# A change to a kernel

A Trainium2 kernel in Tile. Each change is traced through the code before it is run; then its result is given, and at the end why.

## The inputs

From the reference program:

~~~python
D_MODEL = 1024
BATCH = 1
SEQ = 512
DEPTH = 1
CTX_LEN = 256
GRID_W = 64
N_HEADS = 16
N_KV_HEADS = 4
GROUP = N_HEADS // N_KV_HEADS
HEAD_DIM = D_MODEL // N_HEADS
ATTN_WIDTH = N_HEADS * HEAD_DIM
KV_WIDTH = N_KV_HEADS * HEAD_DIM
WINDOW = 128
Q_BLOCK = 128
ROPE_BASE = 10000.0
CONV_WIDTH = D_MODEL
CONV_SIZE = 3
N_EXPERTS = 16
EXPERT_FF = D_MODEL
CAPACITY_FACTOR = 2
N_MOD = 6
IN_WIDTH = ATTN_WIDTH + 2 * KV_WIDTH + 3 * CONV_WIDTH + 2 * D_MODEL
EPS = 1e-6
NEG_INF = -1e30
CHUNK = 64
EXPAND = 2
E_A = EXPAND * D_MODEL // 2
E_B = EXPAND * D_MODEL // 2
A_GROUPS = 8
A_BLOCK = 128
B_GROUPS = 8
CONV_WIDTH_2 = 31
PLE_DIM = 256
NORM_EPS = 1e-6
LN_EPS = 1e-5
N_IN = 3 * E_A + 3 * E_B + 2 * D_MODEL
SPLIT_IDX = [E_A, 2 * E_A, 3 * E_A, 3 * E_A + E_B, 3 * E_A + 2 * E_B,
             3 * E_A + 3 * E_B, 3 * E_A + 3 * E_B + D_MODEL]
_drawn_inputs = setup_inputs
def setup_inputs(seed=0):
    out = dict(first_inputs(seed))
    for name, value in second_inputs(seed + 1).items():
        if name != "x":
            out[name + "_2"] = value
    return out
def setup_inputs(seed=0):
    import zlib
    import numpy as np
    out = dict(_drawn_inputs(seed))
    spreads = {}
    factors = {'ctx': 4.488,
     'b_mod': 2.902,
     'norm1_g': 6.328,
     'attn_sink': 8.0,
     'norm2_g': 28.949,
     'final_norm_g': 2.942,
     'b_in_2': 5.691,
     'a_ln_g_2': 22.746,
     'a_ln_b_2': 56.334,
     'a_bs_2': 8.874,
     'b_conv_b_2': 8.0,
     'b_gn_g_2': 16.178,
     'b_gn_b_2': 43.548,
     'ple_norm_g_2': 38.319,
     'c_ctx': 2.89}
    for name, (base, spread) in spreads.items():
        noise = np.random.default_rng([zlib.crc32(name.encode()), seed]).standard_normal(out[name].shape)
        drawn = base * np.exp(spread * noise) if base else spread * noise
        out[name] = jnp.asarray(drawn.astype(out[name].dtype))
    for name, factor in factors.items():
        out[name] = (out[name] * factor).astype(out[name].dtype)
    return out
~~~

## The kernel

This version passes the check below. Parts that the changes do not touch are left out, as marked.

~~~python
from contextlib import ExitStack
import numpy as np
import concourse.bass as bass
import concourse.tile as tile
from concourse import mybir
from concourse._compat import with_exitstack
F32 = mybir.dt.float32
F32R = mybir.dt.float32r
BF16 = mybir.dt.bfloat16
AF = mybir.ActivationFunctionType
OP = mybir.AluOpType
PSUM = bass.MemoryType.PSUM
T, D, L, HD, NE, CAP = 512, 1024, 256, 64, 16, 64
KT = D // 128
NT = T // 128
NEG = -1e30
def _layout(*parts):
    out, off = {}, 0
    for name, n in parts:
# ... lines 20 to 49 left out
def tile_two_blocks(ctx: ExitStack, tc: tile.TileContext, a, out, dbg=None):
# ... lines 51 to 54 left out
    cp = ctx.enter_context(tc.tile_pool(name="cp", bufs=1))
    bp = ctx.enter_context(tc.tile_pool(name="bp", bufs=10))
    wp = ctx.enter_context(tc.tile_pool(name="wp", bufs=2))
    def big(name, shape, dt=F32):
        return bp.tile([128] + shape, dt, name=name, tag="B")
    def flat(name):
        v = a[name]
        if len(v.shape) > 1:
            names = " ".join(f"d{i}" for i in range(len(v.shape)))
            v = v.rearrange(f"{names} -> ({names})")
        return v
    def rows(name):
        v = flat(name)
        return v.rearrange("(r p) -> r p", p=128), v.shape[0] // 128
# ... lines 69 to 75 left out
    ep = pe_.enter_context(tc.tile_pool(name="ep", bufs=6))
    pa = ExitStack()
    psA = pa.enter_context(tc.tile_pool(name="psA", bufs=6, space=PSUM))
    cur = {"ps": psA}
    def bank(name="pb", shape=(512,), dt=F32):
        return cur["ps"].tile([128] + list(shape), dt, name=name, tag="b")
    def bank2(name="s2"):
        return cur["ps"].tile([128, 1024], F32, name=name, tag="s2", bufs=1)
# ... lines 84 to 90 left out
    vc = ep.tile([16, 128], F32, name="vc", tag="vc", bufs=1)
# ... lines 92 to 94 left out
    xb = [big(f"x{i}", [2, D]) for i in range(2)]
    cb = big("ctx", [2, D])
# ... lines 97 to 102 left out
    col, used = {}, []
    vt_ = big("vrows", [4, 128])
    vt = [vt_[:, i] for i in range(4)]
    loads = []
    for gi, g in enumerate(groups):
        r = 0
        for n in g:
            v, k = rows(n)
            loads.append((vt[gi][r:r + k], v))
            col[n] = (gi, r)
            r += k
        used.append(r)
    cw_rows, _ = rows("b_conv_w_2")
    c1 = 128 - used[1]
    loads += [(vt[1][used[1]:128], cw_rows[0:c1]), (vt[2], cw_rows[c1:c1 + 128]),
# ... lines 118 to 121 left out
    def mod_load(n):
        ws = []
        for half in range(2):
            w = ep.tile([128, 4, 512], F32, name="wm", tag="wm")
            SP.dma_start(out=w, in_=w_mod[half * 512:half * 512 + 512, n * 512:n * 512 + 512]
                         .rearrange("(k p) n -> p k n", p=128))
            ws.append(w)
# ... lines 129 to 131 left out
    cols = [cp.tile([128, 128], F32, name=f"cols{gi}") for gi in range(4)]
    def column(name, i, n=1):
        gi, r = col[name]
        return cols[gi][:, r + i:r + i + n]
    def ctap(tap, ct):
        r = tap * 8 + ct
        gi, r = (1, used[1] + r) if r < c1 else ((2, r - c1) if r < c1 + 128 else (3, r - c1 - 128))
        return cols[gi][:, r:r + 1]
    def brows(tag, name, off=0, n=D, q=None):
        t_ = gp.tile([128, n], F32, name=tag + name, tag=tag)
        (q or POOL).dma_start(out=t_, in_=brow(name, off, n))
        return t_
    mhalf = cp.tile([128, 1], F32, name="mhalf")
    DVE.memset(mhalf, -0.5)
    def power(dst):
        POOL.tensor_tensor(dst, dst, mhalf.to_broadcast(list(dst.shape)), op=OP.pow)
# ... lines 148 to 150 left out
    class Weights:
        def __init__(self, specs, allocs=None):
            self.allocs = {} if allocs is None else allocs
            self.specs, self.raw, self.parts = specs, {}, {}
            self.nd = self.ns = 0
        def load(self, upto):
            while self.nd <= min(upto, len(self.specs) - 1):
                w, c0 = self.specs[self.nd][:2]
                k = w.shape[0] // 128
                raw = wp.tile([128, k, 256], F32, name="wr", tag="wr")
# ... lines 161 to 163 left out
        def begin(self):
            while True:
# ... lines 166 to 169 left out
                raw = self.raw.pop(i)
                if kind != "raw":
                    break
                self.parts[i] = raw
            sh = list(raw.shape[1:])
# ... lines 175 to 179 left out
            self.parts[i] = (hi, lo)
            self.load(i + 2)
            return raw, hi, lo
        def steps(self, i, n=4):
            if i < self.ns or i >= len(self.specs):
                return []
            st = []
            def step(j):
                if not st:
                    st.extend(self.begin())
                raw, hi, lo = st
                k = raw.shape[1] // n
                ks = slice(k * j, k * j + k)
                ACT.activation(hi[:, ks], raw[:, ks], AF.Copy)
                DVE.tensor_sub(lo[:, ks], raw[:, ks], hi[:, ks].bitcast(F32))
            return [lambda j=j: step(j) for j in range(n)]
        def split(self, upto):
            while self.ns <= min(upto, len(self.specs) - 1):
                for f in self.steps(self.ns):
                    f()
        def get(self, i):
            if i not in self.parts and self.specs[i][2:] == ("raw",):
# ... lines 202 to 204 left out
                return self.raw.pop(i)
            self.split(i)
            return self.parts.pop(i)
    class Split:
        def __init__(self, name, n, alloc=None, k=KT):
            alloc = alloc or big
# ... lines 211 to 223 left out
        PE.matmul(ps, ah, bl, start=False, stop=False)
        PE.matmul(ps, al, bh, start=False, stop=last)
    def gemm_ct(ps, w, m, xs, nk=KT):
        wh, wl = w
        ms = slice(m * 128, m * 128 + 128)
        for k in range(nk):
            mm3(ps, wh[:, k, ms], wl[:, k, ms], xs.hi(k), xs.lo(k), k == 0, k == nk - 1)
            yield
    def gemm_tc(ps, w, t, xs, nk=KT):
        wh, wl = w
        ts = slice(t * 128, t * 128 + 128)
        for k in range(nk):
            mm3(ps, xs.hi(k, ts), xs.lo(k, ts), wh[:, k], wl[:, k], k == 0, k == nk - 1)
            if k % 2:
                yield
    def run(gen):
        for _ in gen:
            pass
    RATE = 1.75
    class Filler:
        def __init__(self):
            self.q, self.late, self.acc = [], [], 0.0
        def add(self, gen):
            self.q.append(gen)
        def defer(self, steps, fn):
            self.late.append([steps, fn])
        def tick(self):
            for e in self.late:
                e[0] -= 1
            due = [e for e in self.late if e[0] <= 0]
            self.late = [e for e in self.late if e[0] > 0]
            for e in due:
                e[1]()
        def fill(self, n):
            while n > 0 and self.q:
                try:
                    next(self.q[0])
                    n -= 1
                    self.tick()
                except StopIteration:
                    self.q.pop(0)
        def share(self, rate):
            self.acc += rate
            n = int(self.acc)
            self.acc -= n
            self.fill(n)
        def flush(self):
            while self.late:
                self.late.pop(0)[1]()
        def drain(self):
            self.fill(1e9)
        def run(self, gen):
            for _ in gen:
                self.tick()
    F = Filler()
    p_ = bank()
    PE.transpose(p_[:, :16], vc, ident[:16, :16])
    sT = cp.tile([128, KT, 32], F32, name="sT")
    DVE.memset(sT, 0.0)
    ACT.activation(sT[:, :, 0:2], p_[:, :16].rearrange("p (i k) -> p k i", i=2), AF.Silu)
    modc = cp.tile([128, 48, 2], F32, name="modc")
    def put_cols(gi, n=128):
        p_ = bank()
        PE.transpose(p_[:, :n], vt[gi][:n], ident[:n, :n])
        ACT.activation(cols[gi][:, :n], p_[:, :n], AF.Copy)
    def mod_rows4(n, ws):
        p_ = bank()
        for half in range(2):
            for j in range(4):
                PE.matmul(p_[32 * j:32 * j + 32], sT[:, half * 4 + j, :], ws[half][:, j, :], start=(half == 0),
                          stop=(half == 1), tile_position=(0, 32 * j))
        mr = ep.tile([128, 512], F32, name="mr", tag="mr", bufs=2)
        ACT.activation(mr, p_, AF.Copy)
        return mr
    def mod_cols(n, mr):
        p_ = bank()
        for j in range(4):
            PE.matmul(p_[:, 2 * j:2 * j + 2], mr[:, j * 128:j * 128 + 128], C("sel"), start=True, stop=True)
        DVE.tensor_add(modc[:, 4 * n:4 * n + 4, :], p_[:, 0:8].rearrange("p (a b) -> p a b", b=2),
                       column("b_mod", 4 * n, 4)[:, :, None].to_broadcast([128, 4, 2]))
    ss = cp.tile([128, 6], F32, name="ss")
    rs = cp.tile([128, 6], F32, name="rs")
    xt = [big(f"xt{i}", [4, 512]) for i in range(2)]
    ct_ = big("ctxT", [8, 256])
    def src6(t):
        return xb[t // 2][:, t % 2] if t < 4 else cb[:, t - 4]
    for t0 in (0, 2, 4):
        for t in (t0, t0 + 1):
            ACT.activation(bank2("junk"), src6(t), AF.Square, accum_out=ss[:, t:t + 1])
        rstd(rs[:, t0:t0 + 2], ss[:, t0:t0 + 2], D, 1e-6)
        for t in (t0, t0 + 1):
            DVE.tensor_scalar(src6(t), src6(t), rs[:, t:t + 1], None, op0=OP.mult)
    w_in, w_pa1, w_pc1, w_o1 = a["w_in"][0], a["w_proj_attn"][0], a["w_proj_conv"][0], a["w_out"][0]
    specs = [(w_in, 1024), (w_in, 1280), (w_in, 0)]
    mods = [(w_mod, 2048 + 256 * i, "raw") for i in range(16)]
    specs.append(mods.pop(0))
    for g in range(4):
        part = [(w_in, 256 * (g + 1))] if g < 3 else []
        part += [(w_in, 1536 + 256 * g), (w_in, 3584 + 256 * g), (w_in, 2560 + 256 * g)]
        for p_ in part:
            specs.append(p_)
            if mods:
                specs.append(mods.pop(0))
    for j in range(4):
        specs += [(w_in, 4608 + 256 * j), (w_pa1, 256 * j), (w_in, 5632 + 256 * j), (w_pc1, 256 * j)]
    specs += [(w_o1, 0), (w_o1, 256, "b2"), (w_o1, 512), (w_o1, 768, "b2")]
    wallocs = {}
    W = Weights(specs, wallocs)
    ci = [0]
    def nextw():
        i = ci[0]
        ci[0] += 1
        return i, W.get(i)
    W.load(1)
    mws[1] = mod_load(1)
    mws[3] = mod_load(3)
    for d_, v in loads[2:]:
        SP.dma_start(out=d_, in_=v)
    cst2 = cp.tile([128, CL["cmask"].start - nc0], F32, name="cst2", tag="cst2")
    SP.dma_start(out=cst2, in_=a["consts"][:, nc0:CL["cmask"].start])
    sink = cp.tile([128, 16], F32, name="sink")
    SP.dma_start(out=sink, in_=brow("attn_sink", 0, 16))
    wr_ = cp.tile([128, KT, 16], F32, name="wr_")
    SP.dma_start(out=wr_, in_=a["w_router"][0].rearrange("(k p) e -> p k e", p=128))
    identr = cp.tile([128, 128], F32R, name="identr")
    DVE.tensor_copy(identr, ident)
    put_cols(0, 56)
    def xT(k):
        p_ = bank()
        for i in range(4):
            PE.transpose(p_[:, i * 128:i * 128 + 128], src6(i)[:, k * 128:k * 128 + 128], ident)
        if k % 2:
            ACT.activation(xt[k // 4][:, k % 4], p_, AF.Copy)
        else:
            DVE.tensor_copy(xt[k // 4][:, k % 4], p_)
    def cT(k):
        p_ = bank("pb", (2, 256))
        for j in range(2):
            for i in range(2):
                PE.transpose(p_[:, j, i * 128:i * 128 + 128],
                             src6(4 + i)[:, (k + j) * 128:(k + j) * 128 + 128], ident)
        ACT.activation(ct_[:, k:k + 2], p_, AF.Copy)
    for k in range(4):
        xT(k)
    mr = mod_rows4(0, mws[0])
# ... lines 369 to 376 stand in the diff
    mod_cols(2, mr)
    ga1 = cp.tile([128, 8, 2], F32, name="ga1")
    hc = Split("hc", 256)
    hx = Split("hx", 512)
    def gain1(k0):
        ks = slice(k0, k0 + 4)
        DVE.tensor_scalar(ga1[:, ks], modc[:, 8 + k0:12 + k0, :], 1.0, None, op0=OP.add)
        DVE.tensor_mul(ga1[:, ks], ga1[:, ks], column("norm1_g", k0, 4)[:, :, None].to_broadcast([128, 4, 2]))
    full = big("full", [4, 512])
    def modulated(dst, t_, k, i):
        sc, sh = ga1[:, k, i:i + 1], modc[:, k, i:i + 1]
        l = full[:, k % 4, 0:t_.shape[-1]]
        ACT.activation(dst.hi(k), t_, AF.Identity, bias=sh, scale=sc)
        DVE.tensor_scalar(l, t_, sc, sh, op0=OP.mult, op1=OP.add)
        DVE.tensor_sub(dst.lo(k), l, dst.hi(k).bitcast(F32))
    zer = ep.tile([1, 512], BF16, name="zer", tag="zer", bufs=1)
    DVE.memset(zer, 0.0)
    kvc = bank2("kvc")
    kacc, vacc = [bank("ka") for _ in range(2)], [bank("va") for _ in range(2)]
    for p_ in (*kacc, kvc[:, 0:512], *vacc, kvc[:, 512:1024]):
        PE.matmul(p_, zer[:, 0:128], zer, start=True, stop=False)
    kacc.append(kvc[:, 0:512])
    vacc.append(kvc[:, 512:1024])
    def kv_mm(acc, w, k):
        for part, t0, src in ((2, 0, hc), (0, 0, hx), (1, 2, hx)):
            for j in range(2):
                ts = slice((t0 + j) * 128, (t0 + j) * 128 + 128)
                ps = acc[part][:, 256 * j:256 * j + 256]
                for xh, wz in ((src.hi, 0), (src.hi, 1), (src.lo, 0)):
                    PE.matmul(ps, xh(k, ts), w[wz][:, k], start=False, stop=(k == KT - 1 and j == 1 and xh == src.lo))
    def both(k):
        modulated(hc, ct_[:, k], k, 1)
# ... lines 409 to 436 stand in the diff
    def rope(ps, t0):
        r = sp.tile([128, 2, 4, 64], F32, name="rope", tag="rope", bufs=1)
        s = sp.tile([128, 2, 4, 64], F32, name="ropes", tag="ropes", bufs=1)
        pv = ps.rearrange("p t (h d) -> p t h d", d=64)
        cs = C("cos").rearrange("p (t d) -> p t d", d=64)[:, t0:t0 + 2, None, :].to_broadcast([128, 2, 4, 64])
        DVE.tensor_mul(r, pv, cs)
        sn = C("sin").rearrange("p (t h z f) -> p t h z f", h=2, z=2, f=16)
        p5 = ps.rearrange("p t (q h z f) -> p t q h z f", h=2, z=2, f=16)
        s5 = s.rearrange("p t q (h z f) -> p t q h z f", h=2, z=2, f=16)
        for j in range(2):
            for h in range(2):
                DVE.tensor_mul(s5[:, j, :, h], p5[:, j, :, h, ::-1, :],
                               sn[:, t0 + j, None, h].to_broadcast([128, 4, 2, 16]))
        DVE.tensor_add(r, r, s)
        return r
    kT = [kv.tile([128, 2, 768], F32R, name=f"kT{g}", tag=f"kT{g}") for g in range(4)]
    V = kv.tile([128, 6, 256], F32, name="V", tag="V")
    def k_post(part):
        pk = kacc[part].rearrange("p (t c) -> p t c", t=2)
        kst = big("kst", [2, 4, 2, 2, 64], F32R)
        if part == 2:
            kr = sp.tile([128, 2, 4, 64], F32, name="rope", tag="rope", bufs=1)
            DVE.tensor_copy(kr, pk.rearrange("p t (h d) -> p t h d", d=64))
        else:
            kr = rope(pk, 2 * part)
        for j in range(2):
            ACT.activation(kst[:, j, :, 0, 0, :], kr[:, j], AF.Copy)
            DVE.tensor_copy(kst[:, j, :, 0, 1, :], kst[:, j, :, 0, 0, :].bitcast(F32))
            DVE.tensor_sub(kst[:, j, :, 1, 0, :], kr[:, j], kst[:, j, :, 0, 0, :].bitcast(F32))
            DVE.tensor_copy(kst[:, j, :, 1, 1, :], kst[:, j, :, 1, 0, :].bitcast(F32))
        return kst
    def k_T(part, kst):
        for g in range(4):
            p_ = bank("pT", (2, 2, 128), F32R)
            for j in range(2):
                for z in range(2):
                    PE.transpose(p_[:, z, j, :], kst[:, j, g, z].rearrange("p a d -> p (a d)"), identr)
            dst = kT[g][:, :, part * 256:part * 256 + 256].rearrange("p z (j q) -> p z j q", j=2)
            if g % 2:
                DVE.tensor_copy(dst, p_.bitcast(F32))
            else:
# ... lines 478 to 495 stand in the diff
    yT = [big(f"yT{i}", [4, 512]) for i in range(2)]
    qTs = {}
    qdone = [-1]
    def ahead(nxt, step):
        if nxt and step in (6, 8, 10, 12):
            nxt.pop(0)()
    def q_group(g):
        i, w = nextw()
        nxt = W.steps(i + 1)
        qT = big("qT", [4, 512], F32R)
        qTs[g] = qT
        def q_T(tp, qst):
            for hp in range(2):
                p_ = bank("pT", (2, 2, 128), F32R)
                for hh in range(2):
                    for j in range(2):
                        PE.transpose(p_[:, hh, j, :], qst[:, j, 2 * hp + hh].rearrange("p a d -> p (a d)"), identr)
                dst = qT[:, 2 * hp:2 * hp + 2, tp * 256:tp * 256 + 256].rearrange("p i (j q) -> p i j q", j=2)
                ACT.activation(dst, p_.bitcast(F32), AF.Copy)
            if tp:
                qdone[0] = g
        for tp in range(2):
            pq = bank("pq", (2, 256))
            for j in range(2):
                for s, _ in enumerate(gemm_tc(pq[:, j], w, 2 * tp + j, hx)):
                    ahead(nxt, 8 * tp + 4 * j + s)
                    yield
            qr = rope(pq, 2 * tp)
            qst = sp.tile([128, 2, 4, 2, 64], F32R, name="qst", tag="qst", bufs=1)
            ACT.activation(qst[:, :, :, 0, :], qr, AF.Copy)
            DVE.tensor_sub(qst[:, :, :, 1, :], qr, qst[:, :, :, 0, :].bitcast(F32))
            F.defer(9, lambda tp=tp, qst=qst: q_T(tp, qst))
    def ct_chunk(xs, post, hooks=None):
        i, w = nextw()
        nxt = W.steps(i + 1)
        hooks = hooks or {}
        for m in range(2):
            p_ = bank()
            for s, _ in enumerate(gemm_ct(p_, w, m, xs)):
                ahead(nxt, 8 * m + s)
                for h in hooks.get(8 * m + s, ()):
                    h()
                yield
            post(m, p_)
    def mod256(n, pool):
        i, w = nextw()
        p_ = bank("pb", (256,))
        for k in range(KT):
            j = k % 4
            PE.matmul(p_[32 * j:32 * j + 32], sT[:, k, :], w[:, k], start=(k < 4), stop=(k >= 4),
                      tile_position=(0, 32 * j))
        mr = pool.tile([128, 256], F32, name="mr", tag="mr", bufs=1)
        ACT.activation(mr, p_, AF.Copy)
        def rest():
            p_ = bank("pb", (256,))
            c = 16 + 2 * n
            for j in range(2):
                PE.matmul(p_[:, 2 * j:2 * j + 2], mr[:, j * 128:j * 128 + 128], C("sel"), start=True, stop=True)
            DVE.tensor_add(modc[:, c:c + 2, :], p_[:, 0:4].rearrange("p (a b) -> p a b", b=2),
                           column("b_mod", c, 2)[:, :, None].to_broadcast([128, 2, 2]))
        F.defer(7, rest)
        yield
        yield
    def conv_posts(j):
        zt = []
        def post_u(m, p_):
            if not m:
                zt.append(sp.tile([128, 2, 514], F32, name="zs", tag="zs", bufs=1))
                DVE.memset(zt[0][:, :, 0:1], 0.0)
                DVE.memset(zt[0][:, :, 513:514], 0.0)
            zs = zt[0]
            ACT.activation(zs[:, m, 1:513], p_, AF.Copy)
        def post_c(m, p_):
            zs = zt[0]
            ct = 2 * j + m
            y = yT[ct // 4][:, ct % 4]
            DVE.tensor_mul(zs[:, m, 1:513], p_, zs[:, m, 1:513])
            DVE.tensor_scalar(y, zs[:, m, 0:512], column("conv_w", ct), None, op0=OP.mult)
            for tap in (1, 2):
                DVE.scalar_tensor_tensor(y, zs[:, m, tap:tap + 512], column("conv_w", 8 * tap + ct), y,
                                         op0=OP.mult, op1=OP.add)
        def post_b(m, p_):
            y = yT[(2 * j + m) // 4][:, (2 * j + m) % 4]
            DVE.tensor_mul(y, p_, y)
        return post_u, post_c, post_b
    class Block:
        def __init__(self, g, b):
            self.g, self.b = g, b
            self.kb = kb = [t for t in (b - 1, b, b + 1) if 0 <= t < NT]
            self.nl = nl = len(kb) * 128
            self.n = n = nl + 256
            if b == NT - 1:
                self.lo, self.co, self.s0, self.mask = 256, 0, 0, C("mask")[:, 0:512]
                self.keys = [4, 5] + kb
            else:
                self.lo, self.co, self.s0 = 512 - nl, 512, 512 - nl
                self.mask = C("mask")[:, 896 - n:]
                self.keys = kb + [4, 5]
            self.P = []
        def scores(self, i):
            g, kb, nl, n, lo, co = self.g, self.kb, self.nl, self.n, self.lo, self.co
            if not i:
                self.m4 = sp.tile([128, 4], F32, name="m4", tag="m4")
                self.sm = sp.tile([128, 4], F32, name="sm", tag="sm")
            m4, sm = self.m4, self.sm
            s2 = bank2()
            q = qTs[g][:, i, self.b * 128:self.b * 128 + 128]
            for z in range(2):
                PE.matmul(s2[:, lo:lo + nl], q, kT[g][:, z, kb[0] * 128:kb[0] * 128 + nl], start=(z == 0),
                          stop=(z == 1))
            for z in range(2):
                PE.matmul(s2[:, co:co + 256], q, kT[g][:, z, 512:768], start=(z == 0), stop=(z == 1))
            p_ = sp.tile([128, 640], F32, name="P", tag="P", bufs=8)
            self.P.append(p_)
            DVE.tensor_tensor_reduce(p_[:, :n], s2[:, self.s0:self.s0 + n], self.mask, 1.0,
                                     sink8[:, 4 * g + i:4 * g + i + 1], op0=OP.add, op1=OP.max,
                                     accum_out=m4[:, i:i + 1])
            DVE.tensor_scalar(m4[:, i:i + 1], m4[:, i:i + 1], -0.125, None, op0=OP.mult)
            ACT.activation(p_[:, :n], p_[:, :n], AF.Exp, bias=m4[:, i:i + 1], scale=0.125, accum_out=sm[:, i:i + 1])
        def normalize(self):
            g, sm = self.g, self.sm
            e4 = sp.tile([128, 4], F32, name="e4", tag="e4")
            DVE.tensor_add(e4, sink[:, 4 * g:4 * g + 4], self.m4)
            ACT.activation(e4, e4, AF.Exp)
            DVE.tensor_add(sm, sm, e4)
            DVE.reciprocal(sm, sm)
            for i in range(4):
                DVE.tensor_scalar(self.P[i][:, :self.n], self.P[i][:, :self.n], sm[:, i:i + 1], None, op0=OP.mult)
        def values(self):
            g, b, nk = self.g, self.b, self.n // 128
            po = None
            pt = None
            for kk in range(nk + 1):
                last = pt
                if kk < nk:
                    p_ = bank("pT", (4, 128))
                    for i in range(4):
                        PE.transpose(p_[:, i, :], self.P[i][:, kk * 128:kk * 128 + 128], ident)
                    pt = sp.tile([128, 2, 2, 128], F32, name="PT", tag="PT", bufs=2)
                    ACT.activation(pt, p_.rearrange("p (i h) q -> p i h q", h=2), AF.Copy)
                yield
                if kk:
                    po = po or bank("po", (2, 128))
                    vi = self.keys[kk - 1]
                    for h in range(2):
                        PE.matmul(po[64 * h:64 * h + 64], V[:, vi, g * 64:g * 64 + 64], last[:, :, h, :],
                                  start=(kk == 1), stop=(kk == nk), tile_position=(0, 64 * h))
            ACT.activation(oT[g // 2][:, 2 * (g % 2):2 * (g % 2) + 2, b * 128:b * 128 + 128], po, AF.Copy)
    def order():
        n = 1
        yield mod256(0, sp)
        for g in range(4):
            if g < 3:
                yield q_group(g + 1)
                yield mod256(n, sp)
                n += 1
            for post in conv_posts(g):
                yield ct_chunk(hx, post)
                if n < 16:
# ... lines 655 to 662 stand in the diff
    blocks = [Block(g, b) for g in range(4) for b in range(4)] + [None]
    old = None
    for n, new in enumerate(blocks):
        vals = old.values() if old else iter(())
        if new:
            while qdone[0] < new.g:
                F.fill(1)
        for i in range(5):
            if new and i < 4:
                new.scores(i)
            F.share(RATE)
            if new and i == 3:
                new.normalize()
            next(vals, None)
            F.share(RATE)
        for _ in vals:
            pass
        old = new
    F.drain()
    F.flush()
    pa.close()
    kvp.close()
    gp = ctx.enter_context(tc.tile_pool(name="gp", bufs=1, reuse_waits="tile"))
    pq2 = ExitStack()
    bp2 = pq2.enter_context(tc.tile_pool(name="bp2", bufs=6, reuse_waits="tile"))
    tp = pq2.enter_context(tc.tile_pool(name="tp", bufs=4, reuse_waits="tile"))
    pb = ExitStack()
    cur["ps"] = pb.enter_context(tc.tile_pool(name="psB", bufs=8, space=PSUM, reuse_waits="tile"))
    def big2(name, shape, dt=F32):
        return bp2.tile([128] + shape, dt, name=name, tag="B2")
    def tmp(name="t", shape=(512,), dt=F32):
        return tp.tile([128] + list(shape), dt, name=name, tag="t")
    one = gp.tile([128, 128], F32, name="one")
    DVE.memset(one, 1.0)
    def spread(dst, cols_, tmp_):
        for n in range(2):
            d_ = tmp_()
            DVE.tensor_mul(d_.rearrange("p (a b) -> p a b", b=128), ident[:, None, :].to_broadcast([128, 4, 128]),
                           cols_[:, 4 * n:4 * n + 4, None].to_broadcast([128, 4, 128]))
            p_ = bank()
            PE.matmul(p_, one, d_, start=True, stop=True)
            ACT.activation(dst[:, n * 512:n * 512 + 512], p_, AF.Copy)
    def gate_rows(tag, c):
        g_ = gp.tile([128, D], F32, name=tag, tag=tag)
        spread(g_, modc[:, c:c + 8, 0], tmp)
        return g_
    os_ = Split("os", 512, big2)
    ys_ = Split("ys", 512)
    mg_ = []
    def bigm(name, shape, dt):
        mg_.append(0)
        return (big2 if len(mg_) in (1, 3) else big)(name, shape, dt)
    mg = Split("mg", 512, bigm)
    wallocs["b2"] = lambda sh: (big2("wbh", sh, F32R), big2("wbl", sh, F32R))
    puts = [(lambda k=k: os_.put(k, oT[k // 4][:, k % 4])) for k in range(KT)]
    puts += [(lambda k=k: ys_.put(k, yT[k // 4][:, k % 4])) for k in range(KT)]
    grow = []
    for j in range(4):
        sg = {}
        def gate(m, p_):
            sg[m] = tmp("sg")
            ACT.activation(sg[m], p_, AF.Sigmoid)
        def proj_a(m, p_):
            DVE.tensor_mul(sg[m], p_, sg[m])
            sg[m + 2] = sg[m]
        def proj_c(m, p_):
            DVE.tensor_mul(sg[m], p_, sg[m])
            DVE.tensor_add(sg[m], sg[m], sg[m + 2])
            mg.put(2 * j + m, sg[m])
        for q, (xs, post) in enumerate(((hx, gate), (os_, proj_a), (hx, gate), (ys_, proj_c))):
            hooks = {}
            if j == 0 and q == 0:
                hooks = {3 + k: [puts[k]] for k in range(8)}
            if j == 0 and q == 2:
                hooks = {3 + k: [puts[8 + k]] for k in range(8)}
            if q == 0 and j in (1, 2):
                hooks = {4: [lambda: grow.append(gate_rows("g1b" if j == 1 else "g2b", 16 if j == 1 else 40))]}
            if j == 3 and q == 3:
                i0 = ci[0] + 1
                hooks = {14: [lambda: W.split(i0 + 1)]}
            run(ct_chunk(xs, post, hooks))
    g1b, g2b = grow
    xr = [big(f"xr{i}", [2, D]) for i in range(2)]
    W.load(len(specs) - 2)
# ... lines 747 to 763 left out
    xn = [big(f"xn{z}", [NT, D], BF16) for z in range(3)]
# ... lines 765 to 771 left out
    def small(name, n):
        return cp.tile([128, n], F32, name=name, tag=name, bufs=2)
# ... lines 774 to 777 left out
    def half_T(t, n):
# ... lines 779 to 782 left out
        xTs[t] = tmp("xT", (4, 128))
# ... lines 784 to 825 left out
    def eload(tags):
        for tag in tags.split():
            i = len(etiles)
            if i < len(elist):
                w, e, q = elist[i]
                t_ = epools[tag].tile([128, 2, D], F32, name="ew", tag=tag)
                SP.dma_start(out=t_, in_=wmats[w][e][256 * q:256 * q + 256].rearrange("(k p) n -> p k n", p=128))
                etiles.append((t_, tag))
    def gemm_x1(t, n, ws, hooks):
        p_ = None
        st = 0
        cut = t == NT - 1 and n
        for c in range(2):
            p_ = bank() if cut or not c else p_
            for _ in gemm_tc(p_[:, c * 256:c * 256 + 256], ws[c], t, mg):
                for h in hooks.get(st, ()):
                    h()
                st += 1
# ... lines 844 to 848 left out
    for n in range(2):
        ws = [nextw()[1], nextw()[1]]
        for t in range(NT):
            hooks = {}
            if last:
                lt, ln = last
                hooks = {3: [lambda: half_T(lt, ln)], 5: [lambda: half_mm(lt, ln)]}
                if n and t:
                    hooks[5].append(lambda: xparts1(lt))
# ... lines 858 to 860 left out
            else:
                hooks = {0: [lambda: W.split(ci[0])], 3: [router_prep]}
            if n == 0 and t == 1:
                hooks[1] = [lambda: W.split(ci[0] + 1), lambda: eload("B B B wr wr B2 B2 wh wl wh wl B2 B2 B2 B2")]
# ... lines 865 to 875 left out
    psC = pc.enter_context(tc.tile_pool(name="psC", bufs=2, space=PSUM, reuse_waits="tile"))
    cur["ps"] = psC
    def bank3(name):
        return psC.tile([128, 2, 512], F32, name=name, tag="s2", bufs=3)
# ... lines 880 to 890 left out
    G = big("G", [NT, NE, 64], BF16)
# ... lines 892 to 905 left out
    xe = big("xe", [2, KT, 128])
# ... lines 907 to 933 left out
    def slots_T(i):
        if not i:
            GT.extend(big(f"GT{i}", [4, 512], F32R) for i in range(2))
# ... lines 937 to 970 left out
    for p in range(8):
# ... lines 972 to 1014 left out
        if p == 7:
            rows2 = big("rows2", [2, D])
            spread(rows2[:, 1], column("b_in_2", 8, 8), tmp)
            DVE.tensor_mul(rows2[:, 0], fng, fng)
        py = bank3("py")
        pair_gemm(py, i0 + 16, lambda k, e: hb[:, 1, k * 128 + 64 * e:k * 128 + 64 * e + 64], side)
        ybuf[p] = big("yb", [2, D], F32R)
# ... lines 1022 to 1029 left out
    cv = ctx.enter_context(tc.tile_pool(name="cv", bufs=9, reuse_waits="tile"))
    bp3 = ctx.enter_context(tc.tile_pool(name="bp3", bufs=4, reuse_waits="tile"))
    tq = ctx.enter_context(tc.tile_pool(name="tq", bufs=3, reuse_waits="tile"))
    cur["ps"] = ctx.enter_context(tc.tile_pool(name="psD", bufs=8, space=PSUM, reuse_waits="tile"))
    def big3(name, shape, dt=F32):
        return bp3.tile([128] + shape, dt, name=name, tag="B3")
    def tm(name="t", shape=(512,)):
        return tq.tile([128] + list(shape), F32, name=name, tag="t")
# ... lines 1038 to 1052 left out
    W = Weights(specs, {"mx": lambda sh: (big3("wxh", sh, F32R), big("wxl", sh, F32R))})
# ... lines 1054 to 1058 left out
    W.load(1)
# ... lines 1060 to 1071 left out
    st = gp.tile([128, NT, 4, 6], F32, name="st")
    mv = cp.tile([128, NT, 2], F32, name="mv")
    v = [big(f"v{i}", [2, D]) for i in range(2)]
    def v_chunk(j):
        i, w = nextw()
        nxt = W.steps(i + 1)
        for tp_ in range(2):
            p_ = bank("pv", (2, 256))
            for jj in range(2):
                for s, _ in enumerate(gemm_tc(p_[:, jj], w, 2 * tp_ + jj, h2)):
# ... lines 1082 to 1086 left out
            for jj in range(2):
                DVE.bn_stats(st[:, 2 * tp_ + jj, j], v[tp_][:, jj, 256 * j:256 * j + 256])
# ... lines 1089 to 1108 left out
    dp = ctx.enter_context(tc.tile_pool(name="dp", bufs=1, space=bass.MemoryType.DRAM))
    pw_d = dp.tile([128, NT, D], F32, name="pw_d")
    psp = big("psp", [2, NT, 256], F32R)
    wph = big("wph", [2, D], F32R)
    pTp = big("pTp", [2, 2, 512], F32R)
    wpo = big("wpo", [2, D], F32R)
# ... lines 1115 to 1135 left out
    ws0 = W.steps(0)
    gv = v_chunk(0)
    def vsteps(n):
        for _ in range(n):
# ... lines 1140 to 1157 left out
    ws0.pop(0)()
    ws0.pop(0)()
# ... lines 1160 to 1162 left out
    ws0.pop(0)()
    ws0.pop(0)()
# ... lines 1165 to 1189 left out
    def bg(n):
        while n > 0 and BG:
            BG.pop(0)()
            n -= 1
    bgf = [0.0]
    def run_bg(gen, rate):
        for _ in gen:
# ... lines 1197 to 1206 left out
        def f():
            if k == 0:
                co[ct] = cv.tile([128, 512], F32, name="co", tag="cv")
                DVE.tensor_scalar(co[ct], cin[ct][:, 0:512], ctap(0, ct), column("b_conv_b_2", ct), op0=OP.mult,
                                  op1=OP.add)
            else:
                DVE.scalar_tensor_tensor(co[ct], cin[ct][:, k:k + 512], ctap(k, ct), co[ct], op0=OP.mult, op1=OP.add)
# ... lines 1214 to 1222 left out
    def gn_var(ct):
        PE.matmul(pvar[:32], strip[:, 31 - ct:63 - ct], sqs.pop(ct), start=(ct == 0), stop=(ct == 7))
    def conv_bg(ct):
        for k in range(31):
            BG.append(conv_tap(ct, k))
            if ct and k == 6:
                BG.append(lambda: gn_center(ct - 1))
            if ct and k == 10:
                BG.append(lambda: gn_var(ct - 1))
# ... lines 1232 to 1249 left out
    for t in range(NT):
        DVE.bn_aggr(mv[:, t], st[:, t].rearrange("p a b -> p (a b)"))
# ... lines 1252 to 1256 left out
    def mix(names):
        n = [0]
        def f(name, shape, dt=F32):
            n[0] += 1
            return (big3 if names[n[0] - 1] else big)(name, shape, dt)
# ... lines 1262 to 1264 left out
    for j in range(4):
# ... lines 1266 to 1268 left out
        def mixed(m):
# ... lines 1270 to 1274 left out
            t_ = tm()
            tv = t_.rearrange("p (n i) -> p n i", n=4)
            DVE.scalar_tensor_tensor(tv, pm, column("a_ln_g_2", ct),
                                     wsT[:, 1, ct][:, None, :].to_broadcast([128, 4, 128]), op0=OP.mult, op1=OP.add)
            DVE.tensor_mul(u_, u_, t_)
        def post_z(m, p_):
            ct = 2 * j + m
            t_ = tm()
            ACT.activation(t_, p_, AF.Silu, bias=column("b_in_2", (ZA0 // 128) + ct))
            DVE.tensor_mul(t_, t_, ug[:, ct % 4])
            ya.put(ct, t_)
        run_bg(ct_chunk(h2, post_u), 0.55)
        run_bg(ct_chunk(h2, post_z, {3: [lambda: mixed(0)], 6: [lambda: mixed(1)]}), 0.55)
    ma = [big(f"ma{i}", [4, 512]) for i in range(2)]
# ... lines 1289 to 1313 left out
    for j in range(4):
# ... lines 1315 to 1320 left out
        def post_zb(m, p_):
            ct = 2 * j + m
            t_ = tm()
            ACT.activation(t_, p_, AF.Silu, bias=column("b_in_2", (ZB0 // 128) + ct))
            if j == 0:
                hn(m)
            DVE.tensor_mul(t_, t_, co[ct])
            yb.put(ct, t_)
# ... lines 1329 to 1354 left out
    def take2():
        i0 = ci[0]
        ci[0] += 2
        ws = [W.get(i0), W.get(i0 + 1)]
        W.load(i0 + 3)
        return ws
    x3r = {}
    def norm3(t):
# ... lines 1363 to 1365 left out
        x3r[t] = [cv.tile([128, 512], F32, name="x3r", tag="cv") for _ in range(2)]
# ... lines 1367 to 1379 left out
    def walk(gen, hooks):
        st, p_ = 0, None
        for p_ in gen:
            for h in hooks.get(st, ()):
                h()
            st += 1
        return p_
    ws = take2()
    for t in range(NT):
        post_x3(t, 0, walk(gemm_n(m2, 0, t, ws), {1: [lambda: W.split(ci[0] + 1)]} if t == 1 else {}))
    ws = take2()
    for t in range(NT):
        hooks = {}
        if t == 1:
            hooks[1] = [lambda: W.split(ci[0])]
# ... lines 1395 to 1401 left out
    pwt = [big(f"pw{i}", [2, D]) for i in range(2)]
# ... lines 1403 to 1407 left out
    def post_x4(t, n, p_):
        t_ = tm()
        ACT.activation(t_, p_, AF.Sigmoid)
        DVE.tensor_mul(t_, pwt[t // 2][:, t % 2, half(n)], t_)
        DVE.tensor_add(xrow(t, half(n)), t_, xrow(t, half(n)))
# ... lines 1413 to 1421 left out
    for t in range(NT):
# ... lines 1423 to 1425 left out
        if t == 1:
            hooks[2] = [lambda: put_x3(3)]
            hooks[4] = [lambda: W.split(ci[0])]
        if t == 2:
            hooks[4] = [lambda: W.split(ci[0] + 1)]
# ... lines 1431 to 1440 left out
def kernel(**inputs):
# ... lines 1442 to 1446 left out
    aps = {n: nc.dram_tensor(n, v.shape, mybir.dt.from_np(v.dtype), kind="ExternalInput").ap()
# ... lines 1448 to 1453 left out
~~~

## The check

Each version is built for the chip and then run in the instruction-level simulator with its race detector on. The run must end, and the outputs must be finite and agree with the reference within bounds. A version can fail by a data race, a semaphore race, a deadlock, NaN or inf, wrong values, a read of memory that it has not written, or a refusal by the build. The simulator fills memory that was never written with NaN and refuses most reads of bytes that still belong to an earlier tile. Tile gives a tile its slot at its first write; tiles of one tag take their slots in the order in which the code first writes them, while other ready work may be reordered; a deadlock over slots is found when the kernel is built.

## Change 1, to the kernel above

~~~diff
--- before.py
+++ after.py
@@ -369,8 +369,6 @@
     cT(0)
     cT(2)
     mod_cols(0, mr)
-    for k in range(4, 8):
-        xT(k)
     mr = mod_rows4(2, mws[2])
     cT(4)
     cT(6)
@@ -409,28 +407,39 @@
         modulated(hx, xt[k // 4][:, k % 4], k, 0)
     st = W.steps(0)
     st.pop(0)()
+    wk = W.parts[0]
+    gain1(0)
+    both(0)
+    kv_mm(kacc, wk, 0)
     st.pop(0)()
-    st += W.steps(1)
-    gain1(0)
-    for k in range(4):
-        both(k)
-    for i in (2, 2, 0, 0, 0, 0):
-        st.pop(i)()
-    _, wk = nextw()
-    _, wv = nextw()
-    for k in range(4):
-        kv_mm(kacc, wk, k)
+    xT(4)
+    both(1)
+    st1 = W.steps(1)
+    st1.pop(0)()
+    wv = W.parts[1]
+    xT(5)
+    kv_mm(kacc, wk, 1)
+    kv_mm(vacc, wv, 0)
+    both(2)
+    st1.pop(0)()
+    xT(6)
+    kv_mm(kacc, wk, 2)
+    kv_mm(vacc, wv, 1)
+    both(3)
+    xT(7)
+    for f in st + st1:
+        f()
     mr = mod_rows4(1, mws[1])
-    kv_mm(vacc, wv, 0)
+    kv_mm(kacc, wk, 3)
     mod_cols(1, mr)
-    kv_mm(vacc, wv, 1)
+    kv_mm(vacc, wv, 2)
     mr = mod_rows4(3, mws[3])
-    kv_mm(vacc, wv, 2)
+    kv_mm(vacc, wv, 3)
     mod_cols(3, mr)
     gain1(4)
     for k in range(4, 8):
         both(k)
-    kv_mm(vacc, wv, 3)
+    nextw(), nextw()
     pe_.close()
     kv = kvp.enter_context(tc.tile_pool(name="kv", bufs=1, reuse_waits="tile"))
     sp = pa.enter_context(tc.tile_pool(name="spA", bufs=2, reuse_waits="tile"))
@@ -478,18 +487,19 @@
                 ACT.activation(dst, p_.bitcast(F32), AF.Copy)
     for k in range(4, 8):
         kv_mm(kacc, wk, k)
-    kst = [k_post(2)]
+        if k == 4:
+            kv_mm(vacc, wv, k)
     W.split(2)
-    for k in range(4, 8):
+    kst = [k_post(2), k_post(0)]
+    for k in range(5, 8):
         kv_mm(vacc, wv, k)
-    kst.append(k_post(0))
     for part in (2, 0, 1):
         ACT.activation(V[:, 2 * part:2 * part + 2, :], vacc[part], AF.Copy)
-    k_T(2, kst[0])
     kst.append(k_post(1))
     W.load(3)
-    for gi in range(4):
-        put_cols(gi, 128 if gi else used[0])
+    def columns():
+        for gi in range(4):
+            put_cols(gi, 128 if gi else used[0])
     sink8 = cp.tile([128, 16], F32, name="sink8")
     DVE.tensor_scalar(sink8, sink, 8.0, None, op0=OP.mult)
     oT = [big(f"oT{i}", [4, 512]) for i in range(2)]
@@ -655,8 +665,10 @@
                     yield mod256(n, sp)
                 n += 1
     todo = list(order())
-    F.defer(3, lambda: k_T(0, kst[1]))
-    F.defer(10, lambda: k_T(1, kst[2]))
+    F.defer(2, lambda: k_T(2, kst[0]))
+    F.defer(4, columns)
+    F.defer(7, lambda: k_T(0, kst[1]))
+    F.defer(11, lambda: k_T(1, kst[2]))
     F.run(q_group(0))
     for it in todo:
         F.add(it)
~~~

### Trace

1. Hunks in diff order.
 - H1 drops `for k in range(4, 8): xT(k)` from before `mod_rows4(2, ...)`. It touches `xt[1]` (tag "B", 10 slots), `x0`/`x1`, and banks of tag "b" (6).
 - H2 rewrites the first half of the K/V projection: `W.parts[0]` and `W.parts[1]` are read directly, the steps of weights 0 and 1 are interleaved with `both`, `kv_mm` and `xT(4..7)`, and `nextw(), nextw()` moves to the end.
 - H3 runs `kv_mm(vacc, wv, 4)` inside the kacc loop and k = 5..7 after `k_post(2), k_post(0)`. The direct `k_T(2, kst[0])` goes, and `put_cols` becomes the closure `columns`.
 - H4 defers `k_T(2)`, `columns`, `k_T(0)` and `k_T(1)` by 2, 4, 7 and 11 ticks.

2. Is `W.parts[0]` set when read? `steps(0)` returns four closures. The first calls `begin()`, which does `self.parts[i] = (hi, lo)`, and it runs at `st.pop(0)()` before `wk = W.parts[0]`. `W.steps(1)` comes later and must not return []. Its guard is `i < self.ns`; the line advancing `ns` is left out, but the passing code also called `W.steps(1)` after weight 0 had begun and popped closures from it. The inner `st` in `steps` is a different list from the outer `st`. The final `nextw(), nextw()` takes i = 0 and 1: `i not in self.parts` is false, `split` finds nothing left, and `parts.pop` succeeds. `ci[0]` becomes 2, as before.

3. Are weight slices written before they are read? With k = 8 and n = 4, step j covers slices 2j and 2j+1.
 - `kv_mm(kacc, wk, 0)` follows step 0 of weight 0. Step 1 (slices 2, 3) runs before kacc 1 and 2.
 - `wv`: step 0 precedes vacc 0 and 1. Step 1 precedes the `vacc, wv, 1` call, hence also vacc 2 and 3.
 - `for f in st + st1` runs two remaining steps of each weight, filling slices 4..7 before any k ≥ 4.
 No unwritten slice is read.

4. Is each contraction index added once? kacc: 0, 1, 2, 3, then 4..7. vacc: 0, 1, 2, 3, then 4 in the loop, then 5, 6, 7. Each is eight terms. The six half-kilobank accumulators were opened by the `zer` matmul with `start=True` over each whole bank, and every `kv_mm` has `start=False`. The Trainium skill's PSUM page says a first matmul clears bits only in its own bank and quadrants; `xT` transposes and `mod_rows4` use other banks. No bits of an open sum are cleared.

5. Modulation inputs. `gain1(0)` needs `modc` 8..11 from `mod_cols(2, mr)` and `norm1_g` from `put_cols(0, 56)`; `both(0..3)` also needs `modc` 0..3 from `mod_cols(0, mr)`. All precede. `gain1(4)` needs 12..15 from `mod_cols(3, mr)`, and `both(4..7)` also needs shifts 4..7 from `mod_cols(1, mr)`; both calls precede their readers. `both(4..7)` reads `xt[1]` slices 0..3, written by `xT(4..7)`.

6. Tag "B" slots, the tight place. Can `xt1` obtain a slot at `xT(4)`? First writes so far: x0, x1, ctx, vrows, xt0, ctxT, then in `both(0)` hc.hi, full, hc.lo, hx.hi0, hx.lo0 (taking one tile per 8 KiB, since `Split`'s body is left out). That is 11, but ctx has no reader after `cT(6)`, so its slot passes on and 10 are live. `xt1` would be the eleventh.
 x0 and x1 are read through `xT(7)`. Banks: kacc and vacc hold 4 of 6 "b" banks, so only `xT(4)` and `xT(5)` can transpose ahead. `xT(6)` waits for the copy into `xt1`, so x0 and x1 cannot be freed first. Is this a cycle?

7. Follow the other holder, xt0. Its last reader is `both(3)`. `both(1..3)` needs ga1, modc, ctxT, hc, hx.hi0, hx.lo0 and `full`, all with slots already; `full[:, k % 4]` gives distinct slices, and no bank or `xt1` is needed. Those instructions are ready work that may go ahead of the blocked copy. After `both(3)` xt0 is released and `xt1` takes its slot. Then the copies run, banks return, `xT(6)` and `xT(7)` finish, and x0 and x1 go free.
 At `both(4)` live tiles are vrows, xt1, ctxT, hc.hi, hc.lo, full, hx.hi0, hx.lo0 = 8, and hx.hi1 and hx.lo1 make 10. The old code peaked at the same 10 there. The question closes through reordering, which costs time only.

8. Raw weights: tag "wr" has two slots. `begin` for weight 0 loads raw 2, which waits for raw 0's four steps; weight 1's begin loads raw 3, behind raw 1. Those steps run on ACT and DVE and need no later SP load, so blocked SP DMAs close no cycle. `W.split(2)` still follows the last kacc term, so wk's pair is finished with.

9. K post-processing. `k_post(0)` now runs before vacc 5..7; it reads `kacc[0]`, complete after k = 7. `rope` has one buffer, and its second use waits for the first kst's reads. B live: vrows, hc 2, hx 4 = 7; kst 2, 0 and 1 bring 10 even before hc is freed. vrows now lives until `columns`, but hc is freed after vacc 7, before further B tiles (`qT`, `yT`, `oT`) are first written.

10. Deferred work. `F.run(q_group(0))` ticks once per yield: four `gemm_tc` calls with four yields each, 16 ticks. `k_T(2)`, `columns`, `k_T(0)`, `k_T(1)` run at 2, 4, 7, 11. The first q_T is deferred 9 after tick 8, so it is due at 17. `scores` waits for `qdone`, set by the second q_T, so kT is complete. Are columns read earlier than tick 4? `list(order())` only creates generators and calls `conv_posts`, whose posts read `conv_w` later. `mod256`'s b_mod was already in the first 56 columns. kT and V belong to `kv`, opened earlier.

11. Banks in that stretch: kacc and vacc are released by the three k_posts and V copies. `k_T` and `put_cols` each take a bank, copy it out and let it go, beside one `pq`. No bank wait depends on a later bank.

12. Weighing: every new read has a prior writer, all sums are complete, and the operand kinds are unchanged. The riskiest new access is the first write of `xt1` in a full "B" tag; it closes because `both(3)` frees xt0 without needing `xt1`. The residual risk is a slot deadlock at build if the left-out `Split` lines take more tiles. The forecast is a pass.

Verdict before the run: it passes the check (chance of passing: 82 in 100).

### Result

The version deadlocked.

~~~text
DeadlockException: Deadlock detected!
Tile xt1_110 (needed by I-314, InstTensorCopy from kernel.py::358) is waiting for a slot of tag 'B' of pool 'bp' (bufs=10); all of that tag's slots are held by ctxT_111, full_261, hch0_255, hcl0_256, hxh0_257, hxl0_259, vrows_83, x0_77, x1_78, xt0_109.
Tile wr_277 (needed by I-278, InstDMACopy from kernel.py::161) is waiting for a slot of tag 'wr' (without tag= or offset=, a tile's tag is its name) of pool 'wp' (bufs=2); all of that tag's slots are held by wr_136, wr_138.
If the tiles on a line above must be live at the same time, raise bufs= for their tag or give some of them another tag.
  line 1462, in kernel: with tile.TileContext(nc) as tc:
~~~

## Trying a fix

The first line names `xt1_110`, wanted by the `DVE.tensor_copy` in `xT(4)`. Tag "B" has ten slots and the message lists ten holders: ctxT, full, four hc/hx tiles, vrows, x0, x1 and xt0. The change wrote `xT(4)` before `both(1)`, so the copy stands ahead of the last reads of xt0 in `both(1)` to `both(3)`. x0 and x1 are needed through `xT(7)`. Step 7 relied on later DVE work passing the copy; the build found no such order, likely because the stalled copy holds back DVE work written behind it. The second line, `wr_277`, fits: slots `wr_136` and `wr_138` need the remaining weight steps, also written later. A repair must place xt1's first write after xt0's last reader. All four `xT` calls therefore belong after `both(3)`; moving only `xT(4)` would leave `xT(5)` first.

~~~diff
--- before.py
+++ after.py
@@ -413,19 +413,17 @@
     kv_mm(kacc, wk, 0)
     st.pop(0)()
-    xT(4)
     both(1)
     st1 = W.steps(1)
     st1.pop(0)()
     wv = W.parts[1]
-    xT(5)
     kv_mm(kacc, wk, 1)
     kv_mm(vacc, wv, 0)
     both(2)
     st1.pop(0)()
-    xT(6)
     kv_mm(kacc, wk, 2)
     kv_mm(vacc, wv, 1)
     both(3)
-    xT(7)
+    for k in range(4, 8):
+        xT(k)
     for f in st + st1:
         f()
~~~

After `both(3)` xt0 has no reader left, so xt1 takes its slot and "B" stays at ten. `xT(7)` then frees x0 and x1 for the two hx tiles that `both(4)` first writes. The two spare "b" banks turn over as the copies proceed, and the weight steps that free both "wr" slots follow. Slices 0 to 3 of xt1 are still written before `both(4)`. The main risk is a later slot or ordering fault, around the k_posts or `columns`, that this one hid. Chance of passing: 82 in 100.

The patched version passed the check.

The pass confirms that placing the first write of `xt1` behind `both(3)` removes the deadlock; it does not show why the ordering failed, and the patched version was not run on a chip. It cures the fault for the check. It gives up the interleaving of `xT(4)` to `xT(6)` with the K/V sums. That `both(4)` first writes exactly two more hx tiles rests on the left-out lines of `Split`; the message names only hxh0 and hxl0. "A repair must place xt1's first write after xt0's last reader" is too strong: fewer holders of the tag would also leave a slot.

## Why change 1 failed

A first write in a full tag is safe in code order only if some holder's last access stands before it, or can run while that write waits. The count of slots follows from `bufs=10`, and the order from the lines of change 1. The permission to reorder other ready work promises no slot.

Before the change `xT(4..7)` ran ahead of the first writes of `full`, `hc` and `hx`, so `xt1` was the seventh tile at most.

On a chip. The build stops while the instructions are being ordered, so no program exists and nothing reaches a chip.

The trace in hindsight. Step 7 went wrong: "Those instructions are ready work that may go ahead of the blocked copy." Step 6 had the exact ten holders and asked the right question, but step 7 took permission to reorder for a guarantee. In the printed order `both(3)` comes after `xT(6)`. Freeing a slot rested wholly on later code on the blocked copy's own engine being scheduled early; where each engine keeps its written order, that is enough to reject that step's conclusion. The patched version puts `both(3)` first and needs no such luck.

Step 8 leaned on the same idea: raw 0's last two steps sit in `for f in st + st1`, behind `xT(7)`. Step 4's "half-kilobank" is wrong: four accumulators are banks of tag "b" and two are halves of `kvc`, six full banks. Step 12 ranked this risk first, yet tied it to unseen `Split` tiles, when the count of ten already filled the tag.

To carry over. When a change moves a tile's first write later in the code, list the tiles of its tag live there; if the tag is full, every holder's last access comes after that write in code order and the engines keep their written order, do not count on reordering to free a slot.
